# A change to a kernel

A Trainium2 kernel in Tile for eight cores. Each change is traced through the code before it is run; then its result is given, and at the end why.

## The inputs

From the reference program:

~~~python
D_MODEL = 1024
BATCH = 1
SEQ = 512
DEPTH = 1
CONV_DIM = 512
CONV_WIDTH = 31
GLA_HEADS = 4
GLA_DK = 128
GLA_DV = 256
GLA_LOWRANK = 16
GLA_TAU = 16.0
GLA_CHUNK = 64
QK_DIM = GLA_HEADS * GLA_DK
V_DIM = GLA_HEADS * GLA_DV
N_BRANCH = 2
N_GROUPS = 4
EXPERTS_PER_GROUP = 8
N_EXPERTS = N_GROUPS * EXPERTS_PER_GROUP
TOP_K = 2
D_EXPERT = 512
EPS = 1e-6
N_MOD = 6
IN_SIZES = (2 * CONV_DIM, QK_DIM, QK_DIM, V_DIM, V_DIM, GLA_LOWRANK, N_BRANCH * D_MODEL)
IN_DIM = 2 * CONV_DIM + 2 * QK_DIM + 2 * V_DIM + GLA_LOWRANK + N_BRANCH * D_MODEL
kernel_name = "hybrid_conv_gla_hmoe_adaln_block"
_drawn_inputs = setup_float32
def setup_float32(seed: int = 0) -> dict:
    key = jax.random.key(0)
    ks = jax.random.split(key, 32)
    f32 = jnp.float32
    L, D = DEPTH, D_MODEL
    def nrm(k, shape, scale):
        return jax.random.normal(k, shape, f32) * scale
    def gain(k, shape):
        return 1.0 + 0.05 * jax.random.normal(k, shape, f32)
    return {
        "x": jax.random.normal(ks[0], (BATCH, SEQ, D), f32),
        "c": jax.random.normal(ks[1], (BATCH, D), f32),
        "w_ada": nrm(ks[2], (L, D, N_MOD * D), 0.5 * D ** -0.5),
        "b_ada": nrm(ks[3], (L, N_MOD * D), 0.02),
        "g_norm1": gain(ks[4], (L, D)),
        "w_in": nrm(ks[5], (L, D, IN_DIM), D ** -0.5),
        "w_dw": nrm(ks[6], (L, CONV_WIDTH, 1, CONV_DIM), CONV_WIDTH ** -0.5),
        "b_dw": nrm(ks[7], (L, CONV_DIM), 0.02),
        "g_conv_ln": gain(ks[8], (L, CONV_DIM)),
        "b_conv_ln": nrm(ks[9], (L, CONV_DIM), 0.02),
        "w_conv_pw": nrm(ks[10], (L, CONV_DIM, D), CONV_DIM ** -0.5),
        "b_conv_pw": nrm(ks[11], (L, D), 0.02),
        "w_a2": nrm(ks[12], (L, GLA_LOWRANK, QK_DIM), GLA_LOWRANK ** -0.5),
        "b_a2": nrm(ks[13], (L, QK_DIM), 0.02),
        "g_gla_norm": gain(ks[14], (L, V_DIM)),
        "w_gla_o": nrm(ks[15], (L, V_DIM, D), V_DIM ** -0.5),
        "w_out": nrm(ks[16], (L, D, D), D ** -0.5),
        "g_norm2": gain(ks[17], (L, D)),
        "w_router_g": nrm(ks[18], (L, D, N_GROUPS), D ** -0.5),
        "b_router_g": nrm(ks[19], (L, N_GROUPS), 0.01),
        "w_router_e": nrm(ks[20], (L, D, N_EXPERTS), D ** -0.5),
        "b_router_e": nrm(ks[21], (L, N_EXPERTS), 0.01),
        "w1": nrm(ks[22], (L, N_EXPERTS, D, D_EXPERT), D ** -0.5),
        "w3": nrm(ks[23], (L, N_EXPERTS, D, D_EXPERT), D ** -0.5),
        "w2": nrm(ks[24], (L, N_EXPERTS, D_EXPERT, D), D_EXPERT ** -0.5),
        "w_ada_f": nrm(ks[25], (D, 2 * D), 0.5 * D ** -0.5),
        "b_ada_f": nrm(ks[26], (2 * D,), 0.02),
        "g_final": gain(ks[27], (D,)),
    }
def setup_float32(seed=0):
    import zlib
    import numpy as np
    out = dict(_drawn_inputs(seed))
    spreads = {}
    factors = {'b_ada': 3.148,
     'g_norm1': 4.174,
     'b_dw': 8.0,
     'g_conv_ln': 6.823,
     'b_conv_ln': 23.778,
     'b_conv_pw': 23.677,
     'b_a2': 8.0,
     'g_gla_norm': 7.477,
     'g_norm2': 3.353,
     'b_router_g': 8.0,
     'b_router_e': 31.064}
    for name, (base, spread) in spreads.items():
        noise = np.random.default_rng([zlib.crc32(name.encode()), seed]).standard_normal(out[name].shape)
        drawn = base * np.exp(spread * noise) if base else spread * noise
        out[name] = __import__('jax').numpy.asarray(drawn.astype(out[name].dtype))
    for name, factor in factors.items():
        out[name] = (out[name] * factor).astype(out[name].dtype)
    return out
def setup_inputs():
    return {k: jnp.asarray(v).astype(jnp.bfloat16) for k, v in setup_float32(0).items()}
~~~

## The kernel

This version passes the check below. Parts that the changes do not touch are left out, as marked.

~~~python
import numpy as np
import concourse.bass as bass
import concourse.tile as tile
from concourse import mybir
F32, F16, BF = mybir.dt.float32, mybir.dt.float16, mybir.dt.bfloat16
AF = mybir.ActivationFunctionType
OP = mybir.AluOpType
G8 = [list(range(8))]
ALL = ("core_a", "core_b", "hbm")
D, S, CAP = 1024, 512, 64
EPS = 1e-6
def input_shard_spec():
    return {
        "c": (None, ALL),
        "w_ada": (None, ALL, None),
        "w_ada_f": (ALL, None),
        "w_dw": (None, None, None, ALL),
        "b_dw": (None, ALL),
        "g_conv_ln": (None, ALL),
        "b_conv_ln": (None, ALL),
        "w_conv_pw": (None, None, ALL),
        "b_conv_pw": (None, ALL),
# ... lines 23 to 29 left out
    }
def _pack(cols, dt):
    off, parts, o = {}, [], 0
    for k, v in cols.items():
        off[k] = (o, v.shape[1])
        o += v.shape[1]
        parts.append(v)
    return np.concatenate(parts, 1).astype(dt), off
def _consts():
# ... lines 39 to 51 left out
    a = {
# ... lines 53 to 62 left out
        "pos": np.tile((np.arange(64)[:, None] < np.arange(64)[None, :]) * 1.0, (2, 2)),
        "iota": np.tile(np.arange(1, CAP + 1)[None, :], (128, 1)),
# ... lines 65 to 70 left out
class Pin:
    def __init__(self, eng, tc):
        self._e, self._tc = eng, tc
    def __getattr__(self, n):
        f = getattr(self._e, n)
        def g(*a, **k):
            r = f(*a, **k)
            if hasattr(r, "ins"):
                self._tc.keep_in_program_order(r)
            return r
        return g
def kernel(tc: tile.TileContext, ins: dict, outs: list) -> None:
    nc = tc.nc
    V, A, T, P, SP = (Pin(e, tc) for e in (nc.vector, nc.scalar, nc.tensor, nc.gpsimd, nc.sync))
# ... lines 85 to 97 left out
    ):
        def t(shape, dt, name, tag=None, bufs=1):
            return sb.tile(shape, dt, name=name, tag=tag or name, bufs=bufs)
        def tmp(name, p=128, dt=F32):
            return sb.tile([p, 512], dt, name=name, tag="tmp", bufs=8)
        def ps(shape, dt=F32, name="p"):
            return pp.tile(shape, dt, name=name, tag="ps", bufs=8)
        loads = []
        def after(load, what):
            tc.add_manual_dep(load.ins, what.ins.name, mybir.DependencyInfo(mybir.DependencyClass.Sync, mybir.DependencyReason.DATA), reason="order of exchanges and loads")
        def ld(out_, in_, window=4):
            r_ = SP.dma_start(out=out_, in_=in_)
            if window and len(loads) >= window:
                tc.add_manual_dep(r_.ins, loads[-window].ins.name, mybir.DependencyInfo(mybir.DependencyClass.Sync, mybir.DependencyReason.DATA), reason="paced")
            if window:
                loads.append(r_)
            return r_
# ... lines 115 to 119 left out
        yr = [oga[:, 4 * i:4 * i + 4].rearrange("p a (b f) -> p (a b) f", b=2).bitcast(BF) for i in range(2)]
        u2a = t([128, 8, 512], F16, "u2a")
        u2r = u2a[:]
# ... lines 123 to 141 left out
        dm = t([1, 1], F32, "dm")
        def table(func):
            A.activation(out=dm[:], in_=eps[0:1], func=func)
        V.memset(eps[:], EPS)
# ... lines 146 to 151 left out
        w_in = ins["w_in"]
        def win(c0, n):
            return w_in[0, :, bass.ds(c0, n)].rearrange("(k p) f -> p k f", p=128)
        wqk = t([128, 8, 256], BF, "wqk", tag="w2_1")
        wv = t([128, 8, 256], BF, "wv", tag="w3_1")
        wcr = t([128, 2, 8, 128], BF, "wcr")
# ... lines 158 to 168 left out
        P.dma_start(out=vt[8:9, :], in_=ins["g_gla_norm"][:, :])
        P.dma_start(out=vt[9:10, :], in_=ins["b_conv_pw"][:, :])
        for n_, k_ in enumerate(("b_dw", "g_conv_ln", "b_conv_ln")):
            P.dma_start(out=vt[10 + n_:11 + n_, :].rearrange("o (t f) -> o t f", t=2), in_=ins[k_].unsqueeze(1).to_broadcast([1, 2, 64]) if hasattr(ins[k_], "unsqueeze") else ins[k_][:, :].unsqueeze(1).to_broadcast([1, 2, 64]))
        P.dma_start(out=vt[16:32, 0:64], in_=ins["w_dw"][0, 0:31:2, 0, :])
        P.dma_start(out=vt[17:32, 64:128], in_=ins["w_dw"][0, 1:31:2, 0, :])
        cc_cm = tc.collective(replica_groups=G8, shared_outs=[x_[:] for x_ in shared], sems=16)
        cc = cc_cm.__enter__()
        sems = iter(cc.sems)
        def gather(dst, src, pat):
            s = next(sems)
            inc = cc.remote_dma_broadcast_einops(dst, src, remote_sem=s, repeat=pat)
            cc.wait_inc(s, inc, acquire=[dst])
        def a2a(dst, src, pat):
            s = next(sems)
            inc = cc.remote_dma_broadcast_einops(dst, src, remote_sem=s, rearrange=pat)
            cc.wait_inc(s, inc, acquire=[dst])
        wz = ps([128, 512], name="wz")
        def warm(n):
            for _ in range(n):
                T.matmul(wz[:], lhsT=ident, rhs=cA[:, 0:512], start=True, stop=True)
        warm(6)
        th = t([128, 1], F32, "cth")
        A.activation(out=th[:], in_=csb[:], func=AF.Tanh, scale=0.5)
        ch = t([128, 1], F32, "chalf")
        V.tensor_scalar(out=ch[:], in0=csb[:], scalar1=0.5, scalar2=None, op0=OP.mult)
        ca = t([128, 1], F32, "ca")
        V.scalar_tensor_tensor(out=ca[:], in0=th[:], scalar=1.0, in1=ch[:], op0=OP.add, op1=OP.mult)
        ca32 = t([128, 32], F16, "ca32")
        V.tensor_copy(out=ca32[:], in_=ca[:].to_broadcast([128, 32]))
        ARS = AF.Abs_reciprocal_sqrt
        def mod_partial(wt, dst, eng=None):
            pm = ps([128, 512], name="pm")
            for j in range(4):
                last = T.matmul(pm[32 * j:32 * j + 32, :], lhsT=ca32[:], rhs=wt[:, 512 * j:512 * j + 512], start=True, stop=True, tile_position=(0, 32 * j))
            if eng is V:
                V.tensor_copy(out=dst, in_=pm[:])
            else:
                A.copy(out=dst, in_=pm[:])
            return last
# ... lines 209 to 215 left out
        nrm = lambda a, b: A.activation(out=rsx[:, a:b], in_=ssx[:, a:b], func=ARS, scale=1.0 / D, bias=eps[:])
        def norm(i):
            V.tensor_scalar(out=xn[:, i], in0=x_sb[:, i], scalar1=rsx[:, i:i + 1], scalar2=None, op0=OP.mult)
        sq_a(0)
# ... lines 220 to 242 left out
        A.activation(out=xn[:, 1], in_=x_sb[:, 1], func=AF.Copy, scale=rsx[:, 1:2])
# ... lines 244 to 247 left out
        xT = [ps([128, 2, 512], F16, name=f"pt{kk}") for kk in range(4)]
        def transposes(i):
            for k in range(8):
                T.transpose(xT[k // 2][:, k % 2, 128 * i:128 * i + 128], xn[:, i, 128 * k:128 * k + 128], ident)
# ... lines 252 to 255 left out
        A.copy(out=vT[:], in_=pvt[:])
# ... lines 257 to 271 left out
        V.scalar_tensor_tensor(out=A1[:].rearrange("p (j i) -> p j i", j=2), in0=pv[:, 2:4, :], scalar=1.0, in1=g1s.rearrange("p (j i) -> p j i", j=2), op0=OP.add, op1=OP.mult)
        V.tensor_copy(out=sh1[:].rearrange("p (j i) -> p j i", j=2), in_=pv[:, 0:2, :])
# ... lines 274 to 280 left out
        V.tensor_scalar(out=lgh[:, 0:2], in0=vT[:, 11:13], scalar1=0.5, scalar2=None, op0=OP.mult)
        V.tensor_scalar(out=lgh[:, 2:3], in0=vT[:, 11:12], scalar1=-0.5, scalar2=None, op0=OP.mult)
        V.tensor_scalar(out=gh[:], in0=ggl, scalar1=0.5, scalar2=None, op0=OP.mult)
# ... lines 284 to 297 left out
        w2t = [None] * 4
        def ld1(tile_, w, e):
            src = ins[w][0, e].rearrange("(k p) f -> p k f", p=128)
            k_, f_ = src.shape[1:]
            for j in range(k_):
                for c in range(0, f_, 512):
                    ld(tile_[:, j, c:c + 512], src[:, j, c:c + 512], 7)
# ... lines 305 to 318 left out
        for hf in range(2):
# ... lines 320 to 329 left out
        w2t[0] = t([128, 4, 1024], BF, "w2_0b", tag="w2_0")
        ld1(w2t[0], "w2", 0)
        w2t[1] = t([128, 4, 1024], BF, "w2_1b", tag="w2_1")
# ... lines 333 to 341 left out
        w2t[2] = t([128, 4, 1024], BF, "w2_2b", tag="w2_2")
        ld1(w2t[2], "w2", 2)
        w2t[3] = t([128, 4, 1024], BF, "w2_3b", tag="w2_3")
        ld1(w2t[3], "w2", 3)
        expert_loads = loads[-96:]
        def projT(w, c0, name, order=range(8), mid=None):
            p_ = ps([128, 512], name=name)
            for n_, k in enumerate(order):
                T.matmul(p_[:], lhsT=w[:, k, c0:c0 + 128], rhs=uT[:, k], start=(n_ == 0), stop=(n_ == 7))
                if n_ == 3 and mid is not None:
                    mid()
            return p_
        pq = projT(wqk, 0, "pq", (0, 4, 1, 2, 5, 3, 6, 7))
        pa = ps([128, 512], name="pa1")
        for kk in range(2):
            for j in range(4):
                T.matmul(pa[32 * j:32 * j + 32, :], lhsT=wa1p[:, 2 * j + kk, :], rhs=uT[:, 2 * j + kk], start=(kk == 0), stop=(kk == 1), tile_position=(0, 32 * j))
        a1 = t([128, 512], F16, "a1")
        table(AF.Softplus)
        A.activation(out=a1[:], in_=pa[:], func=AF.Identity, bias=kA["e16"])
        pg = ps([128, 4, 128], name="pg")
        ls = t([128, 4, 128], F16, "ls")
        def decay_logits():
            for i in range(4):
                T.matmul(pg[:, i], lhsT=a1[:, 128 * i:128 * i + 128], rhs=wa2f[:], start=True, stop=True)
        pc = projT(wcg, 0, "pc", mid=decay_logits)
        A.activation(out=ls[:], in_=pg[:], func=AF.Softplus, scale=-1.0)
        table(AF.Exp)
        sg = tmp("sg", 64)
        A.activation(out=sg[:], in_=pc[64:128, :], func=AF.Tanh, scale=0.5)
        V.scalar_tensor_tensor(out=zp[0:64, 30:542], in0=sg[:], scalar=1.0, in1=pc[0:64, :], op0=OP.add, op1=OP.mult)
        dg = t([128, 16, 64], F16, "dg")
        P.tensor_tensor(out=dg[:], in0=kA["dident"].unsqueeze(1).to_broadcast([128, 16, 64]), in1=vT[:, 16:32].unsqueeze(2).to_broadcast([128, 16, 64]), op=OP.mult)
        P.tensor_copy(out=zp[64:128, 31:543], in_=zp[0:64, 30:542])
# ... lines 376 to 390 left out
        V.tensor_copy(out=bsm[:], in_=pb[:, :, 63:64])
        c2s = (slice(0, 2), slice(2, 4))
        for c2 in c2s:
            V.tensor_tensor(out=bc[:, c2], in0=pb[:, c2], in1=bsm[:, c2].to_broadcast([128, 2, 128]), op=OP.subtract)
            V.tensor_scalar(out=bc[:, c2], in0=bc[:, c2], scalar1=40.0, scalar2=-40.0, op0=OP.min, op1=OP.max)
        el = tmp("el")[:, 0:384].rearrange("p (c i) -> p c i", c=3)
        A.activation(out=e1[:, 0:2], in_=bc[:, 0:2], func=AF.Exp)
        A.activation(out=e2[:, 0:2], in_=bc[:, 0:2], func=AF.Exp, scale=-1.0)
        A.activation(out=el, in_=prv[:], func=AF.Exp)
        A.activation(out=e1[:, 2:4], in_=bc[:, 2:4], func=AF.Exp)
        A.activation(out=e2[:, 2:4], in_=bc[:, 2:4], func=AF.Exp, scale=-1.0)
        A.activation(out=em[:, 0].unsqueeze(2), in_=bsm[:], func=AF.Exp)
        A.activation(out=em[:, 1].unsqueeze(2), in_=pb[:, :, 127:128], func=AF.Exp)
        pz = ps([128, 256], name="pz")
        for m in range(16):
            for th_ in range(2):
                T.matmul(pz[64 * th_:64 * th_ + 64, :], lhsT=dg[:, m, :], rhs=zp[:, 2 * m + 256 * th_:2 * m + 256 * th_ + 256], start=(m == 0), stop=(m == 15), tile_position=(0, 64 * th_))
        pkt = ps([128, 3, 128], name="pkt")
        for i in range(3):
            for k in range(8):
                T.matmul(pkt[:, i], lhsT=uT[:, k, 128 * i:128 * i + 128], rhs=wqk[:, k, 128:256], start=(k == 0), stop=(k == 7))
        klt = t([128, 3, 128], F16, "klt")
        for c2 in c2s:
            V.scalar_tensor_tensor(out=qe[:, c2], in0=pq3[:, c2], scalar=128 ** -0.5, in1=e1[:, c2], op0=OP.mult, op1=OP.mult)
            V.tensor_tensor(out=ke[:, c2], in0=pk3[:, c2], in1=e2[:, c2], op=OP.mult)
        zc = t([128, 256], F16, "zc")
        A.activation(out=zc[:], in_=pz[:], func=AF.Identity, scale=0.5, bias=bdw)
        zq = t([128, 256], BF, "zq")
        A.activation(out=zq[:], in_=zc[:], func=AF.Square)
        V.tensor_tensor(out=klt[:], in0=pkt[:], in1=el, op=OP.mult)
# ... lines 421 to 424 left out
        V.tensor_tensor(out=aT[:], in0=pat[:], in1=kA["mask"].unsqueeze(1).to_broadcast([128, 4, 128]), op=OP.mult)
        pl = [ps([64, 256], name=f"pl{th_}") for th_ in range(2)]
        for si, zs in enumerate((zc, zq)):
            for th_ in range(2):
                T.matmul(pl[th_][32 * si:32 * si + 32, :], lhsT=kA["mean"][64 * th_:64 * th_ + 64, :], rhs=zs[64 * th_:64 * th_ + 64, :], start=True, stop=True, tile_position=(64 * th_, 32 * si))
        lns = t([64, 512], F16, "lns")
        for th_ in range(2):
# ... lines 432 to 434 left out
        P.tensor_copy(out=idb[:], in_=ident)
        iotaM = t([128, CAP, 32], F16, "iotaM")
        P.tensor_copy(out=iotaM[:], in_=kA["iota"].unsqueeze(2).to_broadcast([128, CAP, 32]))
        v = t([128, 4, 256], F16, "v")
        for i2 in range(2):
# ... lines 440 to 444 left out
        for g in range(3):
            mod_partial(wa2x[:, 2048 * g:2048 * g + 2048] if g < 2 else waf, msr[:, g], A if g == 1 else V)
        gather(modr2[:], msr[0:128:32], "R p g f -> S (R p g) f")
        pst = ps([128, 4, 2], name="pst")
# ... lines 449 to 452 left out
        for i in range(3):
            T.matmul(pu[:, i] if i < 2 else pu2[:], lhsT=klt[:, i], rhs=v[:, i], start=True, stop=True)
        Ss = tmp("Ss")[:].rearrange("p (c i) -> p c i", c=2)
        Ts = [tmp(f"Ts{i}")[:, 0:256] for i in range(3)]
# ... lines 457 to 459 left out
        A.copy(out=st[:], in_=pst[:])
        V.tensor_copy(out=u0, in_=pu[:, 0])
        I32 = mybir.dt.int32
        va, ny, nb = (t([128, 4], F32, n_) for n_ in ("va", "ny", "nb"))
        y8 = t([128, 8], F16, "y8")
        muv, ex2 = st[:, :, 0], st[:, :, 1]
        P.tensor_tensor(out=va[:], in0=muv, in1=muv, op=OP.mult)
        P.tensor_tensor(out=va[:], in0=ex2, in1=va[:], op=OP.subtract)
        P.tensor_scalar(out=va[:], in0=va[:], scalar1=0.0, scalar2=EPS, op0=OP.max, op1=OP.add)
        V.tensor_scalar(out=ny[:].bitcast(I32), in0=va[:].bitcast(I32), scalar1=1, scalar2=None, op0=OP.logical_shift_right)
        V.tensor_scalar(out=ny[:].bitcast(I32), in0=ny[:].bitcast(I32), scalar1=-1, scalar2=0x5F3759DF, op0=OP.mult, op1=OP.add)
        for it in range(2):
            P.tensor_tensor(out=nb[:], in0=ny[:], in1=ny[:], op=OP.mult)
            P.tensor_tensor(out=nb[:], in0=nb[:], in1=va[:], op=OP.mult)
            P.tensor_scalar(out=nb[:], in0=nb[:], scalar1=-0.5, scalar2=1.5, op0=OP.mult, op1=OP.add)
            P.tensor_tensor(out=ny[:] if it < 1 else y8[:, 0:4], in0=ny[:], in1=nb[:], op=OP.mult)
        P.tensor_tensor(out=y8[:, 4:8], in0=muv, in1=y8[:, 0:4], op=OP.mult)
        A.activation(out=Ts[0], in_=pu[:, 0], func=AF.Copy, scale=emm[:, 1:2])
        V.scalar_tensor_tensor(out=Ss[:, 0], in0=u0, scalar=eml[:, 1:2], in1=pu[:, 1], op0=OP.mult, op1=OP.add)
        A.activation(out=Ts[1], in_=Ss[:, 0], func=AF.Copy, scale=emm[:, 2:3])
        V.scalar_tensor_tensor(out=Ss[:, 1], in0=Ss[:, 0], scalar=eml[:, 2:3], in1=pu2[:], op0=OP.mult, op1=OP.add)
        A.activation(out=Ts[2], in_=Ss[:, 1], func=AF.Copy, scale=emm[:, 3:4])
        pr = projT(wr_, 0, "pr")
        ths = tmp("ths")
        A.activation(out=ths[:], in_=pr[:], func=AF.Tanh, scale=0.5)
        sr = tmp("sr")
        V.scalar_tensor_tensor(out=sr[:], in0=ths[:], scalar=1.0, in1=pr[:], op0=OP.add, op1=OP.mult)
        po = [ps([128, 4, 128], name=f"po{h_}") for h_ in range(2)]
        plm = ps([128, 2, 256], name="plm")
        def po_half(h_):
            hs_ = slice(128 * h_, 128 * h_ + 128)
            for i in range(4):
                if h_ == 1 and i == 2:
                    ln_rows()
                T.matmul(po[h_][:, i], lhsT=v[:, i, hs_], rhs=aT[:, i], start=True, stop=(i == 0))
                if i > 0:
                    T.matmul(po[h_][:, i], lhsT=Ts[i - 1][:, hs_], rhs=qe[:, i], start=False, stop=True)
        def ln_rows():
            for si in range(2):
                for i in range(4):
                    th_ = i // 2
                    T.matmul(plm[64 * th_:64 * th_ + 64, si, 128 * (i % 2):128 * (i % 2) + 128], lhsT=ident[0:8, 4 * si + i:4 * si + i + 1].to_broadcast([8, 64]), rhs=yT[:], start=True, stop=True, tile_position=(0, 64 * th_))
        po_half(0)
        warm(1)
# ... lines 504 to 506 left out
        A.copy(out=yT[:], in_=pyT[:])
# ... lines 508 to 511 left out
        A.activation(out=o2[:, 0], in_=po[0].rearrange("p c i -> p (c i)"), func=AF.Square)
        A.activation(out=o2[:, 1], in_=po[1].rearrange("p c i -> p (c i)"), func=AF.Square)
        zn = t([128, 256], F16, "zn")
        zb = t([128, 256], F16, "zb")
        V.scalar_tensor_tensor(out=zn[:], in0=zc[:], scalar=lgh[:, 0:1], in1=plm[:, 0], op0=OP.mult, op1=OP.mult)
        V.scalar_tensor_tensor(out=zn[:], in0=plm[:, 1], scalar=lgh[:, 2:3], in1=zn[:], op0=OP.mult, op1=OP.add)
        V.tensor_scalar(out=zb[:], in0=zn[:], scalar1=lgh[:, 1:2], scalar2=None, op0=OP.add)
        V.tensor_tensor(out=ogf[:], in0=po[0].rearrange("p c i -> p (c i)"), in1=sr[:], op=OP.mult)
        tz = t([128, 256], F16, "tz")
        A.activation(out=tz[:], in_=zn[:], func=AF.Tanh, bias=lgh[:, 1:2])
        table(ARS)
        zz = t([128, 256], F16, "zz")
        V.scalar_tensor_tensor(out=zz[:], in0=tz[:], scalar=1.0, in1=zb[:], op0=OP.add, op1=OP.mult)
        gather(zall, zz[:], "R p f -> S p R f")
        pss = ps([128, 512], name="pss")
# ... lines 527 to 530 left out
        for th_ in range(2):
            cs = slice(256 * th_, 256 * th_ + 256)
            A.activation(out=rsb[:, cs], in_=pss[:, cs], func=ARS, scale=1.0 / 256, bias=eps[:])
            V.scalar_tensor_tensor(out=og[:, th_], in0=ogf[:, cs], scalar=gh[:], in1=rsb[:, cs], op0=OP.mult, op1=OP.mult)
            gather(ogr[th_], og[:, th_], "R p f -> S p R f")
        table(AF.Tanh)
        mhl = t([64, 512], F16, "mhl", tag="a1")
        P.memset(mhl[:], 0.0)
# ... lines 539 to 541 left out
        V.tensor_copy(out=mhl[0:12, :], in_=pvs[0:12, :])
        V.tensor_tensor(out=mhl[32:44, :], in0=pvs[0:12, :], in1=mhl[0:12, :], op=OP.subtract)
        gt = []
        for b in (1, 0):
            pgt = projT(wgt, 128 * b, "pgt")
            tg = tmp(f"tg{b}")
            A.activation(out=tg[:], in_=pgt[:], func=AF.Tanh, scale=0.5)
            g_ = t([128, 512], F16, f"gt{b}")
            V.tensor_scalar(out=g_[:], in0=tg[:], scalar1=0.5, scalar2=0.5, op0=OP.mult, op1=OP.add)
            gt.insert(0, g_)
        vecs = {}
        vnames = ["ga1", "sh2", "sc2", "ga2", "shf", "scf"]
        def mod_vec(n, gain=False):
            vi = vnames.index(n)
            def rows(dst, lhs, rhs):
                for hf in range(2):
                    T.matmul(dst[64 * hf:64 * hf + 64, :], lhsT=lhs(hf), rhs=rhs, start=True, stop=True, tile_position=(0, 64 * hf))
            pm = ps([128, 512], name="pvec")
            rows(pm, lambda hf: kA["selv"][0:64, 2 * vi + hf:2 * vi + hf + 1].to_broadcast([64, 64]), mhl[:])
            vecs[n] = t([128, 512], F32, "v_" + n)
            A.copy(out=vecs[n][:], in_=pm[:])
            if gain:
                q = 16 if n == "sc2" else 18
                pg_ = ps([128, 512], name="pgn")
                rows(pg_, lambda hf: ident[0:20, q + hf:q + hf + 1].to_broadcast([20, 64]), b16[:])
                V.scalar_tensor_tensor(out=vecs[n][:], in0=vecs[n][:], scalar=1.0, in1=pg_[:], op0=OP.add, op1=OP.mult)
        mm1 = tmp("mm1")
        mm2 = tmp("mm2")
# ... lines 570 to 572 left out
        for r in range(8):
            for th_ in range(2):
                T.matmul(pyc[th_][:], lhsT=wpw[64 * th_:64 * th_ + 64, r, :], rhs=zall[64 * th_:64 * th_ + 64, r], start=(r == 0), stop=(r == 7), tile_position=(64 * th_, 0))
        for th_, c2 in enumerate(halves):
            V.scalar_tensor_tensor(out=mm1[:, c2], in0=pyc[th_][:], scalar=bpw, in1=gt[0][:, c2], op0=OP.add, op1=OP.mult)
        warm(2)
        for th_, c2 in enumerate(halves):
            pyg = ps([128, 256], name="pyg")
            for r in range(8):
                T.matmul(pyg[:], lhsT=wgo[:, r, :], rhs=ogr[th_][:, r], start=(r == 0), stop=(r == 7))
            V.tensor_tensor(out=mm2[:, c2], in0=pyg[:], in1=gt[1][:, c2], op=OP.mult)
            V.tensor_tensor(out=mT[:, c2], in0=mm1[:, c2], in1=mm2[:, c2], op=OP.add)
        a2a(mTr[:], mT[:].rearrange("p (s f) -> p s f", s=8), "R p S f -> S p R f")
        table(ARS)
        mod_vec("ga1")
# ... lines 588 to 595 left out
        V.tensor_copy(out=shT[:, 0].rearrange("p (r j) -> p r j", r=2), in_=shv)
        V.tensor_tensor(out=shT[:, 1].rearrange("p (r j) -> p r j", r=2), in0=shv, in1=shT[:, 0].rearrange("p (r j) -> p r j", r=2), op=OP.subtract)
# ... lines 598 to 603 left out
        V.tensor_copy(out=lgc[:], in_=plc[:])
        py = ps([128, 512], name="py")
        for k in range(8):
            for hf in range(2):
                T.matmul(py[64 * hf:64 * hf + 64, :], lhsT=mTr[:, k], rhs=wo[k // 4][:, k % 4, 512 * hf:512 * hf + 512], start=(k == 0), stop=(k == 7), tile_position=(0, 64 * hf))
        h = t([128, 512], F32, "h", tag="junk")
        u2 = t([128, 512], F16, "u2")
        sq2 = t([128, 2], F32, "sq2")
        pr2 = ps([128, 1], name="prr")
        for i, cs in enumerate(halves):
            V.tensor_tensor(out=h[:, cs], in0=py[:, cs], in1=vecs["ga1"][:, cs], op=OP.mult)
            V.tensor_tensor(out=h[:, cs], in0=h[:, cs], in1=xo[:, cs], op=OP.add)
            A.activation(out=junk2[:, cs], in_=h[:, cs], func=AF.Square, accum_out=sq2[:, i:i + 1])
            T.matmul(pr2[:], lhsT=kB["pair"], rhs=sq2[:, i:i + 1], start=(i == 0), stop=(i == 1))
# ... lines 618 to 624 left out
        A.copy(out=u2T[:, 0:2], in_=put[:, 0:2])
        rs2 = t([128, 1], F32, "rs2")
        A.activation(out=rs2[:], in_=pr2[:], func=ARS, scale=1.0 / D, bias=eps[:])
        A.copy(out=u2T[:, 2:4], in_=put[:, 2:4])
        table(AF.Exp)
        V.scalar_tensor_tensor(out=u2[:], in0=hs16[:], scalar=rs2[:], in1=vecs["sh2"][:], op0=OP.mult, op1=OP.add)
        gather(u2r, u2[:], "R p f -> S p R f")
        u2_sent = cc.last_trigger
        pl_ = ps([128, 36], name="plg")
        for n_, k in enumerate((0, 4, 1, 5, 2, 6, 3, 7)):
            for half in range(2):
                T.matmul(pl_[64 * half:64 * half + 64, :], lhsT=u2T[:, k % 4, 64 * (k // 4):64 * (k // 4) + 64], rhs=wr[:, k, :], start=(n_ == 0), stop=(n_ == 7), tile_position=(0, 64 * half))
        lg = t([128, 36], F32, "lg")
        V.scalar_tensor_tensor(out=lg[:], in0=pl_[:], scalar=rs2[:], in1=lgc[:], op0=OP.mult, op1=OP.add)
        gm = t([128, 8], F32, "gm")
        V.tensor_reduce(out=gm[:, 0:1], in_=lg[:, 0:4], axis=mybir.AxisListType.X, op=OP.max)
        bigm = t([128, 4], F32, "bigm")
        V.tensor_scalar(out=bigm[:], in0=lg[:, 0:4], scalar1=gm[:, 0:1], scalar2=-1e30, op0=OP.is_lt, op1=OP.mult)
        lem = t([128, 4, 8], F32, "lem")
        V.tensor_tensor(out=lem[:], in0=lg[:, 4:36].rearrange("p (g e) -> p g e", g=4), in1=bigm[:].unsqueeze(2).to_broadcast([128, 4, 8]), op=OP.add)
        V.tensor_scalar(out=gm[:, 1:2], in0=gm[:, 0:1], scalar1=-1.0, scalar2=None, op0=OP.mult)
        lemf = lem[:].rearrange("p g e -> p (g e)")
        mx = t([128, 8], F32, "mx")
        V.max(out=mx[:], in_=lemf)
        eg = t([128, 4], F32, "eg")
        A.activation(out=eg[:], in_=lg[:, 0:4], func=AF.Exp, bias=gm[:, 1:2], accum_out=gm[:, 2:3])
        nv = t([128, 1], F32, "nv")
        V.tensor_scalar(out=nv[:], in0=mx[:, 0:1], scalar1=-1.0, scalar2=None, op0=OP.mult)
        ee = t([128, 32], F32, "ee")
        A.activation(out=ee[:], in_=lemf, func=AF.Exp, bias=nv[:])
        den = t([128, 3], F32, "den")
        em2 = t([128, 32], F32, "em2")
        V.scalar_tensor_tensor(out=em2[:], in0=lemf, scalar=mx[:, 1:2], in1=ee[:], op0=OP.is_ge, op1=OP.mult, accum_out=den[:, 0:1])
        V.tensor_tensor(out=den[:, 1:2], in0=den[:, 0:1], in1=gm[:, 2:3], op=OP.mult)
        V.reciprocal(out=den[:, 2:3], in_=den[:, 1:2])
        comb = t([128, 32], F32, "comb")
        V.tensor_scalar(out=comb[:], in0=em2[:], scalar1=den[:, 2:3], scalar2=None, op0=OP.mult)
        a2a(cbr[:], comb[:].rearrange("p (s e) -> p s e", s=8), "R p S e -> S p R e")
        after(expert_loads[41], u2_sent)
        after(expert_loads[42], cc.last_trigger)
        g2s = t([128, 2, 2, 256], F16, "g2s")
        for hf in range(2):
            pg2 = ps([128, 2, 256], name="pg2")
            c_ = 2 * vnames.index("ga2") + hf
            T.matmul(pg2.rearrange("p a b -> p (a b)"), lhsT=kA["selv"][0:64, c_:c_ + 1].to_broadcast([64, 128]), rhs=mhl[:], start=True, stop=True)
            A.copy(out=g2s[:, :, hf], in_=pg2[:])
        mod_vec("shf")
        mod_vec("scf", True)
        hh = t([128, 2, 512], BF, "hh", tag="qe")
        P.tensor_copy(out=hh[:, 0], in_=h[:])
        P.tensor_tensor(out=hh[:, 1], in0=h[:], in1=hh[:, 0], op=OP.subtract)
        warm(9)
        cbf = cbr[:].rearrange("p r e -> p (r e)")
        mk = t([128, 32], F16, "mk")
        V.tensor_scalar(out=mk[:], in0=cbf, scalar1=0.0, scalar2=None, op0=OP.is_gt)
        ppos = ps([128, 32], name="ppos")
        T.matmul(ppos[:], lhsT=kA["pos"][0:64, :], rhs=mk[0:64, :], start=True, stop=False)
        for r in range(1, 8):
            T.matmul(ppos[:, 4 * r:32], lhsT=ones[0:64, :], rhs=mk[0:64, 0:32 - 4 * r], start=False, stop=(r == 7))
        posm = t([128, 32], F16, "posm")
        V.scalar_tensor_tensor(out=posm[:], in0=ppos[:], scalar=1.0, in1=mk[:], op0=OP.add, op1=OP.mult)
        Pm = t([128, CAP, 32], F16, "Pm", tag="uT")
        warm(4)
        for rg in (slice(0, 16), slice(16, 32)):
            V.tensor_tensor(out=Pm[:, :, rg], in0=iotaM[:, :, rg], in1=posm[:, rg].unsqueeze(1).to_broadcast([128, CAP, 16]), op=OP.is_equal)
        c16r = t([128, 32], F16, "c16r")
        V.tensor_copy(out=c16r[:], in_=cbf)
        Pw = t([128, 32, CAP], F16, "Pw", tag="iotaM")
        Pr = Pm[:].rearrange("p s (r e) -> p r e s", r=8)
        pcn = ps([1, 32], name="pcn")
        T.matmul(pcn[:], lhsT=ones[0:64, 0:1], rhs=mk[0:64, :], start=True, stop=True)
        cn4 = t([1, 4], F32, "cn4")
        cni = t([1, 1], mybir.dt.int32, "cni")
        V.tensor_reduce(out=cn4[:], in_=pcn[:].rearrange("p (r e) -> p e r", r=8), axis=mybir.AxisListType.X, op=OP.add)
        V.tensor_reduce(out=cni[:], in_=cn4[:], axis=mybir.AxisListType.X, op=OP.max)
        P.tensor_tensor(out=Pw[:], in0=Pm[:].rearrange("p s c -> p c s"), in1=c16r[:].unsqueeze(2).to_broadcast([128, 32, CAP]), op=OP.mult)
        Pwr = Pw[:].rearrange("p (r q j) s -> p r q (j s)", r=8, q=2)
        xg = t([128, 8, 256], F16, "xg", tag="wcr")
        for q in range(4):
            px = [ps([128, 256], name=f"px{hf}") for hf in range(2)]
            for r in range(8):
                for hf in range(2):
                    T.matmul(px[hf][:], lhsT=u2r[64 * hf:64 * hf + 64, r, 128 * q:128 * q + 128], rhs=Pr[64 * hf:64 * hf + 64, r], start=(r == 0), stop=(r == 7), tile_position=(64 * hf, 0))
            V.tensor_copy(out=xg[:, q], in_=px[0][:])
            A.copy(out=xg[:, 4 + q], in_=px[1][:])
        hid = t([128, 4, 4, 64], F16, "hid", tag="v")
        ye = t([128, 2, 2, 2, 256], BF, "ye")
        PT = t([128, 2, 8, 64], F16, "PT", tag="dg")
        def up(e):
            ph = ps([128, 2, 4, 64], name="ph")
            for a_, wt in ((0, w1t[e]), (1, w3t[e])):
                for f in range(4):
                    for k in range(8):
                        T.matmul(ph[:, a_, f], lhsT=wt[:, k, 128 * f:128 * f + 128], rhs=xg[:, k, 64 * e:64 * e + 64], start=(k == 0), stop=(k == 7))
            tt = tmp("tt")[:, 0:256].rearrange("p (f s) -> p f s", f=4)
            sl = tmp("sl")[:, 0:256].rearrange("p (f s) -> p f s", f=4)
            A.activation(out=tt, in_=ph[:, 0], func=AF.Tanh, scale=0.5)
            V.scalar_tensor_tensor(out=sl, in0=tt, scalar=1.0, in1=ph[:, 0], op0=OP.add, op1=OP.mult)
            V.scalar_tensor_tensor(out=hid[:, e], in0=sl, scalar=0.5, in1=ph[:, 1], op0=OP.mult, op1=OP.mult)
        def overflow():
            with tc.If(most > CAP):
                with tc.For_i(CAP, most, CAP):
                    V.tensor_scalar(out=posm[:], in0=posm[:], scalar1=float(-CAP), scalar2=None, op0=OP.add)
                    posr = posm[:].rearrange("p (r e) -> p r e", r=8)
                    cr = c16r[:].rearrange("p (r e) -> p r e", r=8)
                    for e in range(4):
                        oh = tmp("oh", dt=F16)[:].rearrange("p (r s) -> p r s", r=8)
                        ow = tmp("ow", dt=F16)[:].rearrange("p (r s) -> p r s", r=8)
                        V.tensor_tensor(out=oh, in0=kA["iota"].unsqueeze(1).to_broadcast([128, 8, CAP]), in1=posr[:, :, e:e + 1].to_broadcast([128, 8, CAP]), op=OP.is_equal)
                        V.tensor_tensor(out=ow, in0=oh, in1=cr[:, :, e:e + 1].to_broadcast([128, 8, CAP]), op=OP.mult)
                        xs = tmp("xs", 64)[:].bitcast(F16).rearrange("p (h f) -> p h f", h=2)
                        for hf in range(2):
                            pxo = ps([64, 512], name="pxo")
                            for r in range(8):
                                T.matmul(pxo[:], lhsT=oh[64 * hf:64 * hf + 64, r], rhs=u2r[64 * hf:64 * hf + 64, r], start=(r == 0), stop=(r == 7), tile_position=(64 * hf, 0))
                            V.tensor_copy(out=xs[:, hf], in_=pxo[:])
                        pxt = ps([128, 8, 64], F16, name="pxt")
                        for k in range(8):
                            T.transpose(pxt[:, k], xs[:, k // 4, 128 * (k % 4):128 * (k % 4) + 128], ident[0:64, 0:64])
                        xe = tmp("xe", dt=F16)[:].rearrange("p (k s) -> p k s", k=8)
                        V.tensor_copy(out=xe, in_=pxt[:])
                        pho = [ps([64, 512], name=f"pho{i}") for i in range(2)]
                        for i, wt in enumerate((w1t[e], w3t[e])):
                            for k in range(8):
                                T.matmul(pho[i][:], lhsT=xe[:, k], rhs=wt[:, k, :], start=(k == 0), stop=(k == 7))
                        tt, sl = tmp("tto", 64), tmp("slo", 64)
                        A.activation(out=tt[:], in_=pho[0][:], func=AF.Tanh, scale=0.5)
                        V.scalar_tensor_tensor(out=sl[:], in0=tt[:], scalar=1.0, in1=pho[0][:], op0=OP.add, op1=OP.mult)
                        hs_ = tmp("hso", 64, F16)
                        V.scalar_tensor_tensor(out=hs_[:], in0=sl[:], scalar=0.5, in1=pho[1][:], op0=OP.mult, op1=OP.mult)
                        pht = ps([128, 4, 64], F16, name="pht")
                        for f in range(4):
                            T.transpose(pht[:, f], hs_[:, 128 * f:128 * f + 128], ident[0:64, 0:64])
                        hT = tmp("hTo", dt=F16)[:, 0:256].rearrange("p (f s) -> p f s", f=4)
                        V.tensor_copy(out=hT, in_=pht[:])
                        yo = tmp("yo", 64)[:].bitcast(BF)
                        for hf in range(2):
                            pyo = ps([64, 512], name="pyo")
                            for f in range(4):
                                T.matmul(pyo[:], lhsT=hT[:, f], rhs=w2t[e][:, f, 512 * hf:512 * hf + 512], start=(f == 0), stop=(f == 3))
                            V.tensor_tensor(out=yo[:, 512 * hf:512 * hf + 512].rearrange("p (c x) -> p c x", c=2), in0=pyo[:].rearrange("p (c x) -> p c x", c=2), in1=g2s[0:64, :, hf], op=OP.mult)
                        pwt = ps([64, 8, 64], F16, name="pwt")
                        for r in range(8):
                            T.transpose(pwt[:, r], ow[0:64, r], ident[0:64, 0:64])
                        wT = tmp("wTo", 64, F16)[:].rearrange("p (r s) -> p r s", r=8)
                        V.tensor_copy(out=wT, in_=pwt[:])
                        for r in range(8):
                            pso = ps([128, 2, 256], name="pso")
                            for hf in range(2):
                                T.matmul(pso[64 * hf:64 * hf + 64].rearrange("p a b -> p (a b)"), lhsT=wT[:, r], rhs=yo[:, 512 * hf:512 * hf + 512], start=True, stop=True, tile_position=(0, 64 * hf))
                            V.tensor_tensor(out=ypt[:, :, r], in0=ypt[:, :, r], in1=pso[:], op=OP.add)
        def down(q):
            for c2 in range(2):
                pe_ = ps([128, 2, 256], name="pye")
                for f in range(4):
                    for j in range(2):
                        e = 2 * q + j
                        w_ = w2t[e][:, f].rearrange("p (h c x) -> p c h x", h=2, c=2)[:, c2]
                        T.matmul(pe_[64 * j:64 * j + 64], lhsT=hid[:, e, f], rhs=w_, start=(f == 0), stop=(f == 3), tile_position=(0, 64 * j))
                V.tensor_tensor(out=ye[:, q, c2], in0=pe_[:], in1=g2s[:, c2], op=OP.mult)
        up(0)
        most = nc.values_load(cni[:], min_val=0, max_val=512)
        up(1)
        up(2)
        ppt = [ps([128, 2, 4, 64], F16, name=f"ppt{i}") for i in range(2)]
        for q in range(2):
            for r in range(8):
                p0 = 64 * (r % 2)
                T.transpose(ppt[r % 2][:, q, r // 2], Pwr[p0:p0 + 64, r, q], ident[p0:p0 + 64, p0:p0 + 64], tile_position=(p0, 0))
        for i in range(2):
            (V.tensor_copy, A.copy)[i](out=PT[:, :, i::2], in_=ppt[i][:])
        up(3)
        down(0)
        down(1)
        h2 = t([128, 512], F32, "h2", tag="ke")
        ypt = t([128, 2, 8, 256], BF, "ypt", tag="uT")
        for c2 in range(2):
            yp = ypt[:, c2]
            for s2 in range(4):
                py_ = ps([128, 2, 256], name="pys")
                for s in range(2):
                    for q in range(2):
                        for hf in range(2):
                            T.matmul(py_[64 * hf:64 * hf + 64, s], lhsT=PT[:, q, 2 * s2 + s], rhs=ye[:, q, c2, hf], start=(q == 0), stop=(q == 1), tile_position=(0, 64 * hf))
                if s2 % 2 == 0:
                    V.tensor_copy(out=yp[:, 2 * s2:2 * s2 + 2], in_=py_[:])
                else:
                    A.copy(out=yp[:, 2 * s2:2 * s2 + 2], in_=py_[:])
        overflow()
        for c2 in range(2):
            a2a(yr[c2], ypt[:, c2], "R p S f -> S p R f")
        table(ARS)
        sqf = t([128, 2], F32, "sqf")
        table(ARS)
        warm(8)
        prf = ps([128, 1], name="prf")
        for c2 in range(2):
            cs = slice(256 * c2, 256 * c2 + 256)
            pyt = ps([128, 256], name="pyt")
            for i in range(2):
                T.matmul(pyt[:], lhsT=idb[:], rhs=hh[:, i, cs], start=(i == 0), stop=False)
            for r in range(8):
                T.matmul(pyt[:], lhsT=idb[:], rhs=yr[c2][:, r], start=False, stop=(r == 7))
            A.activation(out=junk2[:, cs], in_=pyt[:], func=AF.Square, accum_out=sqf[:, c2:c2 + 1])
            V.tensor_tensor(out=h2[:, cs], in0=pyt[:], in1=vecs["scf"][:, cs], op=OP.mult)
        for c2 in range(2):
            T.matmul(prf[:], lhsT=kB["pair"], rhs=sqf[:, c2:c2 + 1], start=(c2 == 0), stop=(c2 == 1))
        rsf = t([128, 1], F32, "rsf")
        A.activation(out=rsf[:], in_=prf[:], func=ARS, scale=1.0 / D, bias=eps[:])
        for c2 in range(2):
            cs = slice(256 * c2, 256 * c2 + 256)
            fin = t([128, 256], BF, "fin", bufs=2)
            V.scalar_tensor_tensor(out=fin[:], in0=h2[:, cs], scalar=rsf[:], in1=vecs["shf"][:, cs], op0=OP.mult, op1=OP.add)
            gather(fr[c2], fin[:], "R p f -> S p R f")
            for hf in range(2):
                eng = (SP, A)[hf]
                eng.dma_start(out=out[0].rearrange("(r p) f -> p r f", p=64)[:, :, 512 * hf + 256 * c2:512 * hf + 256 * c2 + 256], in_=fr[c2][64 * hf:64 * hf + 64])
        cc_cm.__exit__(None, None, None)
~~~

## The check

Each version is built for the chip and then run in the instruction-level simulator with its race detector on. The run must end, and the outputs must be finite and agree with the reference within bounds. A version can fail by a data race, a semaphore race, a deadlock, NaN or inf, wrong values, a read of memory that it has not written, or a refusal by the build. The simulator fills memory that was never written with NaN and refuses most reads of bytes that still belong to an earlier tile. Tile gives a tile its slot at its first write; tiles of one tag take their slots in the order in which the code first writes them, while other ready work may be reordered; a deadlock over slots is found when the kernel is built.

## Change 1, to the kernel above

~~~diff
--- before.py
+++ after.py
@@ -656,12 +656,12 @@
         em2 = t([128, 32], F32, "em2")
         V.scalar_tensor_tensor(out=em2[:], in0=lemf, scalar=mx[:, 1:2], in1=ee[:], op0=OP.is_ge, op1=OP.mult, accum_out=den[:, 0:1])
         V.tensor_tensor(out=den[:, 1:2], in0=den[:, 0:1], in1=gm[:, 2:3], op=OP.mult)
-        V.reciprocal(out=den[:, 2:3], in_=den[:, 1:2])
+        recip = V.reciprocal(out=den[:, 2:3], in_=den[:, 1:2])
         comb = t([128, 32], F32, "comb")
         V.tensor_scalar(out=comb[:], in0=em2[:], scalar1=den[:, 2:3], scalar2=None, op0=OP.mult)
         a2a(cbr[:], comb[:].rearrange("p (s e) -> p s e", s=8), "R p S e -> S p R e")
-        after(expert_loads[41], u2_sent)
-        after(expert_loads[42], cc.last_trigger)
+        after(expert_loads[46], u2_sent)
+        after(expert_loads[47], recip)
         g2s = t([128, 2, 2, 256], F16, "g2s")
         for hf in range(2):
             pg2 = ps([128, 2, 256], name="pg2")
@@ -723,10 +723,17 @@
             V.scalar_tensor_tensor(out=hid[:, e], in0=sl, scalar=0.5, in1=ph[:, 1], op0=OP.mult, op1=OP.mult)
         def overflow():
             with tc.If(most > CAP):
+                V.memset(ypx[:], 0.0)
                 with tc.For_i(CAP, most, CAP):
                     V.tensor_scalar(out=posm[:], in0=posm[:], scalar1=float(-CAP), scalar2=None, op0=OP.add)
                     posr = posm[:].rearrange("p (r e) -> p r e", r=8)
                     cr = c16r[:].rearrange("p (r e) -> p r e", r=8)
+                    banks = [ps([128, 512], name=f"ob{i}") for i in range(5)]
+                    turn = [0]
+                    def bank(p, dt=F32):
+                        turn[0] += 1
+                        bk = banks[turn[0] % 5]
+                        return (bk[:] if dt is F32 else bk[:].bitcast(dt))[0:p]
                     for e in range(4):
                         oh = tmp("oh", dt=F16)[:].rearrange("p (r s) -> p r s", r=8)
                         ow = tmp("ow", dt=F16)[:].rearrange("p (r s) -> p r s", r=8)
@@ -734,45 +741,46 @@
                         V.tensor_tensor(out=ow, in0=oh, in1=cr[:, :, e:e + 1].to_broadcast([128, 8, CAP]), op=OP.mult)
                         xs = tmp("xs", 64)[:].bitcast(F16).rearrange("p (h f) -> p h f", h=2)
                         for hf in range(2):
-                            pxo = ps([64, 512], name="pxo")
+                            pxo = bank(64)
                             for r in range(8):
-                                T.matmul(pxo[:], lhsT=oh[64 * hf:64 * hf + 64, r], rhs=u2r[64 * hf:64 * hf + 64, r], start=(r == 0), stop=(r == 7), tile_position=(64 * hf, 0))
-                            V.tensor_copy(out=xs[:, hf], in_=pxo[:])
-                        pxt = ps([128, 8, 64], F16, name="pxt")
+                                T.matmul(pxo, lhsT=oh[64 * hf:64 * hf + 64, r], rhs=u2r[64 * hf:64 * hf + 64, r], start=(r == 0), stop=(r == 7), tile_position=(64 * hf, 0))
+                            V.tensor_copy(out=xs[:, hf], in_=pxo)
+                        pxt = bank(128, F16)[:, 0:512].rearrange("p (k s) -> p k s", k=8)
                         for k in range(8):
                             T.transpose(pxt[:, k], xs[:, k // 4, 128 * (k % 4):128 * (k % 4) + 128], ident[0:64, 0:64])
                         xe = tmp("xe", dt=F16)[:].rearrange("p (k s) -> p k s", k=8)
-                        V.tensor_copy(out=xe, in_=pxt[:])
-                        pho = [ps([64, 512], name=f"pho{i}") for i in range(2)]
+                        V.tensor_copy(out=xe, in_=pxt)
+                        pho = [bank(64) for i in range(2)]
                         for i, wt in enumerate((w1t[e], w3t[e])):
                             for k in range(8):
-                                T.matmul(pho[i][:], lhsT=xe[:, k], rhs=wt[:, k, :], start=(k == 0), stop=(k == 7))
+                                T.matmul(pho[i], lhsT=xe[:, k], rhs=wt[:, k, :], start=(k == 0), stop=(k == 7))
                         tt, sl = tmp("tto", 64), tmp("slo", 64)
-                        A.activation(out=tt[:], in_=pho[0][:], func=AF.Tanh, scale=0.5)
-                        V.scalar_tensor_tensor(out=sl[:], in0=tt[:], scalar=1.0, in1=pho[0][:], op0=OP.add, op1=OP.mult)
+                        A.activation(out=tt[:], in_=pho[0], func=AF.Tanh, scale=0.5)
+                        V.scalar_tensor_tensor(out=sl[:], in0=tt[:], scalar=1.0, in1=pho[0], op0=OP.add, op1=OP.mult)
                         hs_ = tmp("hso", 64, F16)
-                        V.scalar_tensor_tensor(out=hs_[:], in0=sl[:], scalar=0.5, in1=pho[1][:], op0=OP.mult, op1=OP.mult)
-                        pht = ps([128, 4, 64], F16, name="pht")
+                        V.scalar_tensor_tensor(out=hs_[:], in0=sl[:], scalar=0.5, in1=pho[1], op0=OP.mult, op1=OP.mult)
+                        pht = bank(128, F16)[:, 0:256].rearrange("p (k s) -> p k s", k=4)
                         for f in range(4):
                             T.transpose(pht[:, f], hs_[:, 128 * f:128 * f + 128], ident[0:64, 0:64])
                         hT = tmp("hTo", dt=F16)[:, 0:256].rearrange("p (f s) -> p f s", f=4)
-                        V.tensor_copy(out=hT, in_=pht[:])
+                        V.tensor_copy(out=hT, in_=pht)
                         yo = tmp("yo", 64)[:].bitcast(BF)
                         for hf in range(2):
-                            pyo = ps([64, 512], name="pyo")
+                            pyo = bank(64)
                             for f in range(4):
-                                T.matmul(pyo[:], lhsT=hT[:, f], rhs=w2t[e][:, f, 512 * hf:512 * hf + 512], start=(f == 0), stop=(f == 3))
-                            V.tensor_tensor(out=yo[:, 512 * hf:512 * hf + 512].rearrange("p (c x) -> p c x", c=2), in0=pyo[:].rearrange("p (c x) -> p c x", c=2), in1=g2s[0:64, :, hf], op=OP.mult)
-                        pwt = ps([64, 8, 64], F16, name="pwt")
+                                T.matmul(pyo, lhsT=hT[:, f], rhs=w2t[e][:, f, 512 * hf:512 * hf + 512], start=(f == 0), stop=(f == 3))
+                            V.tensor_tensor(out=yo[:, 512 * hf:512 * hf + 512].rearrange("p (c x) -> p c x", c=2), in0=pyo.rearrange("p (c x) -> p c x", c=2), in1=g2s[0:64, :, hf], op=OP.mult)
+                        pwt = bank(64, F16)[:, 0:512].rearrange("p (k s) -> p k s", k=8)
                         for r in range(8):
                             T.transpose(pwt[:, r], ow[0:64, r], ident[0:64, 0:64])
                         wT = tmp("wTo", 64, F16)[:].rearrange("p (r s) -> p r s", r=8)
-                        V.tensor_copy(out=wT, in_=pwt[:])
+                        V.tensor_copy(out=wT, in_=pwt)
                         for r in range(8):
-                            pso = ps([128, 2, 256], name="pso")
+                            pso = bank(128).rearrange("p (a b) -> p a b", a=2)
                             for hf in range(2):
                                 T.matmul(pso[64 * hf:64 * hf + 64].rearrange("p a b -> p (a b)"), lhsT=wT[:, r], rhs=yo[:, 512 * hf:512 * hf + 512], start=True, stop=True, tile_position=(0, 64 * hf))
-                            V.tensor_tensor(out=ypt[:, :, r], in0=ypt[:, :, r], in1=pso[:], op=OP.add)
+                            V.tensor_tensor(out=ypt[:, 0, r], in0=ypt[:, 0, r], in1=pso[:, 0], op=OP.add)
+                            V.tensor_tensor(out=ypx[:, r], in0=ypx[:, r], in1=pso[:, 1], op=OP.add)
         def down(q):
             for c2 in range(2):
                 pe_ = ps([128, 2, 256], name="pye")
@@ -798,6 +806,8 @@
         down(1)
         h2 = t([128, 512], F32, "h2", tag="ke")
         ypt = t([128, 2, 8, 256], BF, "ypt", tag="uT")
+        ypx = t([128, 8, 256], BF, "ypx", tag="wcr")
+        P.memset(ypx[:, 0, 0:1], 0.0)
         for c2 in range(2):
             yp = ypt[:, c2]
             for s2 in range(4):
@@ -810,9 +820,12 @@
                     V.tensor_copy(out=yp[:, 2 * s2:2 * s2 + 2], in_=py_[:])
                 else:
                     A.copy(out=yp[:, 2 * s2:2 * s2 + 2], in_=py_[:])
-        overflow()
-        for c2 in range(2):
-            a2a(yr[c2], ypt[:, c2], "R p S f -> S p R f")
+            if c2 == 0:
+                overflow()
+            else:
+                with tc.If(most > CAP):
+                    V.tensor_tensor(out=yp, in0=yp, in1=ypx[:], op=OP.add)
+            a2a(yr[c2], yp, "R p S f -> S p R f")
         table(ARS)
         sqf = t([128, 2], F32, "sqf")
         table(ARS)
~~~

### Trace

1. The hunks in order.
 - Hunk 1: `recip` names the reciprocal's instruction. The waits move from `expert_loads[41]`/`[42]` to `[46]`/`[47]`; the second now waits on `recip` instead of the comb trigger. It touches the SP queue and Tile's semaphores.
 - Hunk 2: `V.memset(ypx[:], 0.0)` inside the If; five `[128, 512]` F32 tiles of tag "ps" per loop body, and a rotating `bank(p, dt)`.
 - Hunk 3: `pxo`, `pxt`, `pho`, `pht`, `pyo`, `pwt`, `pso` become views of those banks. The add into `ypt[:, :, r]` splits into `ypt[:, 0, r]` and `ypx[:, r]`.
 - Hunk 4: `ypx`, `[128, 8, 256]` BF, tag "wcr", with a one-element GpSimd memset.
 - Hunk 5: `overflow()` moves inside the c2 loop after c2 = 0. For c2 = 1 a second `tc.If(most > CAP)` adds `ypx`. Each `a2a` follows its own half.

2. Can the moved load waits form a cycle? `after(load, what)` makes the load wait for `what`. `expert_loads` is the last 96 loads; `ld1` makes 8 per tile (w1/w3: 8 rows × 1 piece; w2: 4 × 2), so 12 tiles. Indices 40 to 47 are one tile, number 5. Before, load 40 already ran without an exchange wait, so that tile's slot had to be free then; loads 42 to 47 write the same slot and ask for no new one. Load 48 was behind 42 in the SP order and now is behind 47. The old load 42 waited for the comb trigger, which needs `comb`, which needs `recip`; a program that ended shows `recip` needs no load from 42 on, and therefore none from 47 on. Likewise `u2_sent` needed none from 41 on. The pacing only points at earlier loads. No cycle arises. Which tile is number 5 is in lines left out, but the argument does not need it.

3. Is `recip` usable as an object with `.ins`? `Pin.__getattr__` returns `r`, and tests `hasattr(r, "ins")`; `ld` uses `r_.ins` from the same wrapper. Removing the comb-trigger wait takes no data protection away: the loads write expert weight tiles, while the trigger reads `comb`. Slot releases remain Tile's own dependencies.

4. Does `ypx` land on live bytes? Tag "wcr" has one slot. `wcr` is 2·8·128·2 = 4096 bytes per partition, `xg` 8·256·2 = 4096, `ypx` 8·256·2 = 4096, so no growth. `xg` is last read in `up(3)`, which is called before `down(0)` and before `P.memset(ypx[:, 0, 0:1], 0.0)`. `overflow` reads `u2r`, never `xg`. The GpSimd memset waits for the matmuls of `up(3)`, which wait for nothing of GpSimd that comes after. Its operand is SBUF, legal. It also gives the slot outside the If, so neither If has to allocate it.

5. Does every read of `ypx` find written bytes? On a core with most ≤ 64, neither If runs and nobody reads it. With most = 100: the first If runs, `V.memset` fills all 2048 elements, the loop adds into `ypx[:, r]` for r = 0..7, and the second If, on the same register value, reads `ypx[:]`. The only unconditional write covers one element, but all reads lie under the same condition as the full memset. The memset stands before the For_i, so a second trip (most = 150: starts 64 and 128) does not erase the first trip's sums.

6. PSUM space. "ps" has 8 slots of one bank. `wz` is written from the first `warm(6)` and used again by `warm(8)` after the loop, so it holds one. `ppt`, `ph`, `pye` tiles are read before, and the four `pys` of c2 = 0 are evacuated. Five banks need five of the remaining seven. Each bank tile is 512·4 = 2048 bytes, exactly one bank. All five are used: turns 1..5 take banks 1, 2, 3, 4, 0.

7. Rotation by hand. One expert takes 2 + 1 + 2 + 1 + 2 + 1 + 8 = 17 turns.
 - e = 0: `pxo` banks 1, 2; `pxt` 3; `pho` 4, 0; `pht` 1; `pyo` 2, 3; `pwt` 4; `pso` 0, 1, 2, 3, 4, 0, 1, 2.
 - e = 1 begins at turn 18, bank 3, last used by `pso` r = 3 (turn 13), already read by both adds.
 - e = 3 begins at turn 52 (bank 2) and ends at turn 68 (bank 3).
 Are any two views live in one bank? Only `pho` keeps two at once, banks 4 and 0; for e = 1 they are turns 21 and 22, banks 1 and 2. Always adjacent, never equal. `pho[0]` is read by both ScalarE and VectorE, but `sl` needs `tt`, so those reads are ordered.

8. Could two TensorE writes of different row tiles meet in one bank? The two `pxo` halves sit at rows 0 and 64, in adjacent banks. Every reuse of a bank has a VectorE read between, which Tile orders after the earlier writes and before the next. The Trainium skill's PSUM page makes this hazard one of concurrent accesses; here a semaphore chain T → V → T separates them. The two `pso` matmuls at columns 0 and 64 use different quadrants, both with `start=True`, so neither clears the other's bits.

9. Shapes and types. `bk[:].bitcast(F16)` is `[128, 1024]`; `[0:128]`, then `[:, 0:512]`, then "p (k s)" with k = 8 gives `[128, 8, 64]`. `pht` takes 256 → `[128, 4, 64]`; `pwt` `[64, 8, 64]`. Transposes write runs of 64 two-byte elements from 128-byte boundaries, so the page's pair rule puts each in place. VectorE reads F16 from PSUM, which is allowed. `bank(64)` matmuls fill all 512 columns before they are read. Stale content cannot enter: each group begins with `start=True`, and a transpose overwrites.

10. Values. `pso` columns are (a b) with a = c2, from `yo`'s "(c x)". `pso[:, 0]` goes to `ypt[:, 0, r]`, `pso[:, 1]` to `ypx[:, r]`; both `[128, 256]`, one PSUM and one SBUF input. At c2 = 0 only `ypt[:, 0]` exists, and only that half is touched. At c2 = 1 the four copies fill `yp`, then `yp + ypx` completes it. The sum is merely rounded in a different order in bf16, by an amount like the previous version's repeated bf16 adds.

11. Is something needed later destroyed by running `overflow` first? c2 = 1 reads `PT` and `ye[:, q, 1]`. The overflow body writes `posm`, tmp tiles, banks, `ypt[:, 0]`, `ypx`. `PT` has tag "dg" and `ye` its own, so both survive. `posm` has no later reader. tmp use is unchanged.

12. Exchanges. Can `a2a(yr[0])` with a second If behind it hang? The send reads `ypt[:, 0]`; the c2 = 1 copies and add write `ypt[:, 1]`, disjoint. `yr[0]` and `yr[1]` are `oga[:, 0:4]` and `oga[:, 4:8]`, last read by the `pyg` matmuls before `mT`'s exchange, and a peer cannot reach this send without later data from this core. The count and order of exchanges stay the same. The loop with its semaphore reset lies before the first send; the second If has no loop. How the builder places the acquire wait around an If is not printed.

13. Weighing. No step ends in a fault. The riskiest access is the read of `ypx[:]` in the second If; it is closed by `V.memset(ypx[:], 0.0)` under the identical condition `most > CAP`. The residual risk is how an outstanding exchange behaves across the second If. The forecast is that the version will pass.

Verdict before the run: it passes the check (chance of passing: 80 in 100).

### Result

The version passed the check.

## Why change 1 passed

A near version deadlocked:

~~~text
concourse.bass_interp.DeadlockException: Deadlock detected!
Tile pxo_1572 (needed by I-1552, BassTileConditionalBlock from kernel.py::725) is waiting for a slot of tag 'ps' of pool 'ps' (bufs=8); only 1 of that tag's slots is held (by wz_152), but this control-flow block can't start until as many are free as its body uses.
If the tiles on a line above must be live at the same time, raise bufs= for their tag or give some of them another tag.
Core 0, ins I-2091, InstRemoteDMABroadcastHostgenTriggerAnt from kernel.py::184 deadlocked waiting for instruction I-2069, InstTensorTensor from kernel.py::77 to complete in instruction I-2091
[cut]
~~~

From that version to this one:

~~~diff
--- before.py
+++ after.py
@@ -729,4 +729,10 @@
                     posr = posm[:].rearrange("p (r e) -> p r e", r=8)
                     cr = c16r[:].rearrange("p (r e) -> p r e", r=8)
+                    banks = [ps([128, 512], name=f"ob{i}") for i in range(5)]
+                    turn = [0]
+                    def bank(p, dt=F32):
+                        turn[0] += 1
+                        bk = banks[turn[0] % 5]
+                        return (bk[:] if dt is F32 else bk[:].bitcast(dt))[0:p]
                     for e in range(4):
                         oh = tmp("oh", dt=F16)[:].rearrange("p (r s) -> p r s", r=8)
@@ -736,40 +742,40 @@
                         xs = tmp("xs", 64)[:].bitcast(F16).rearrange("p (h f) -> p h f", h=2)
                         for hf in range(2):
-                            pxo = ps([64, 512], name="pxo")
+                            pxo = bank(64)
                             for r in range(8):
-                                T.matmul(pxo[:], lhsT=oh[64 * hf:64 * hf + 64, r], rhs=u2r[64 * hf:64 * hf + 64, r], start=(r == 0), stop=(r == 7), tile_position=(64 * hf, 0))
-                            V.tensor_copy(out=xs[:, hf], in_=pxo[:])
-                        pxt = ps([128, 8, 64], F16, name="pxt")
+                                T.matmul(pxo, lhsT=oh[64 * hf:64 * hf + 64, r], rhs=u2r[64 * hf:64 * hf + 64, r], start=(r == 0), stop=(r == 7), tile_position=(64 * hf, 0))
+                            V.tensor_copy(out=xs[:, hf], in_=pxo)
+                        pxt = bank(128, F16)[:, 0:512].rearrange("p (k s) -> p k s", k=8)
                         for k in range(8):
                             T.transpose(pxt[:, k], xs[:, k // 4, 128 * (k % 4):128 * (k % 4) + 128], ident[0:64, 0:64])
                         xe = tmp("xe", dt=F16)[:].rearrange("p (k s) -> p k s", k=8)
-                        V.tensor_copy(out=xe, in_=pxt[:])
-                        pho = [ps([64, 512], name=f"pho{i}") for i in range(2)]
+                        V.tensor_copy(out=xe, in_=pxt)
+                        pho = [bank(64) for i in range(2)]
                         for i, wt in enumerate((w1t[e], w3t[e])):
                             for k in range(8):
-                                T.matmul(pho[i][:], lhsT=xe[:, k], rhs=wt[:, k, :], start=(k == 0), stop=(k == 7))
+                                T.matmul(pho[i], lhsT=xe[:, k], rhs=wt[:, k, :], start=(k == 0), stop=(k == 7))
                         tt, sl = tmp("tto", 64), tmp("slo", 64)
-                        A.activation(out=tt[:], in_=pho[0][:], func=AF.Tanh, scale=0.5)
-                        V.scalar_tensor_tensor(out=sl[:], in0=tt[:], scalar=1.0, in1=pho[0][:], op0=OP.add, op1=OP.mult)
+                        A.activation(out=tt[:], in_=pho[0], func=AF.Tanh, scale=0.5)
+                        V.scalar_tensor_tensor(out=sl[:], in0=tt[:], scalar=1.0, in1=pho[0], op0=OP.add, op1=OP.mult)
                         hs_ = tmp("hso", 64, F16)
-                        V.scalar_tensor_tensor(out=hs_[:], in0=sl[:], scalar=0.5, in1=pho[1][:], op0=OP.mult, op1=OP.mult)
-                        pht = ps([128, 4, 64], F16, name="pht")
+                        V.scalar_tensor_tensor(out=hs_[:], in0=sl[:], scalar=0.5, in1=pho[1], op0=OP.mult, op1=OP.mult)
+                        pht = bank(128, F16)[:, 0:256].rearrange("p (k s) -> p k s", k=4)
                         for f in range(4):
                             T.transpose(pht[:, f], hs_[:, 128 * f:128 * f + 128], ident[0:64, 0:64])
                         hT = tmp("hTo", dt=F16)[:, 0:256].rearrange("p (f s) -> p f s", f=4)
-                        V.tensor_copy(out=hT, in_=pht[:])
+                        V.tensor_copy(out=hT, in_=pht)
                         yo = tmp("yo", 64)[:].bitcast(BF)
                         for hf in range(2):
-                            pyo = ps([64, 512], name="pyo")
+                            pyo = bank(64)
                             for f in range(4):
-                                T.matmul(pyo[:], lhsT=hT[:, f], rhs=w2t[e][:, f, 512 * hf:512 * hf + 512], start=(f == 0), stop=(f == 3))
-                            V.tensor_tensor(out=yo[:, 512 * hf:512 * hf + 512].rearrange("p (c x) -> p c x", c=2), in0=pyo[:].rearrange("p (c x) -> p c x", c=2), in1=g2s[0:64, :, hf], op=OP.mult)
-                        pwt = ps([64, 8, 64], F16, name="pwt")
+                                T.matmul(pyo, lhsT=hT[:, f], rhs=w2t[e][:, f, 512 * hf:512 * hf + 512], start=(f == 0), stop=(f == 3))
+                            V.tensor_tensor(out=yo[:, 512 * hf:512 * hf + 512].rearrange("p (c x) -> p c x", c=2), in0=pyo.rearrange("p (c x) -> p c x", c=2), in1=g2s[0:64, :, hf], op=OP.mult)
+                        pwt = bank(64, F16)[:, 0:512].rearrange("p (k s) -> p k s", k=8)
                         for r in range(8):
                             T.transpose(pwt[:, r], ow[0:64, r], ident[0:64, 0:64])
                         wT = tmp("wTo", 64, F16)[:].rearrange("p (r s) -> p r s", r=8)
-                        V.tensor_copy(out=wT, in_=pwt[:])
+                        V.tensor_copy(out=wT, in_=pwt)
                         for r in range(8):
-                            pso = ps([128, 2, 256], name="pso")
+                            pso = bank(128).rearrange("p (a b) -> p a b", a=2)
                             for hf in range(2):
                                 T.matmul(pso[64 * hf:64 * hf + 64].rearrange("p a b -> p (a b)"), lhsT=wT[:, r], rhs=yo[:, 512 * hf:512 * hf + 512], start=True, stop=True, tile_position=(0, 64 * hf))
~~~

The place that could most easily have broken is PSUM room for the conditional block. Now `banks = [ps([128, 512], name=f"ob{i}") for i in range(5)]` is the body's only request of tag "ps". `wz` holds one of eight slots, seven remain, five suffice.

The near version asked `ps(...)` for each of `pxo`, `pxt`, `pho`, `pht`, `pyo`, `pwt` and `pso`. Its message gives the deciding rule: only `wz_152` is held, but the block "can't start until as many are free as its body uses". That body therefore wanted all eight (inferred; no count is printed).

The kernel before the change had the same per-call tiles. There only `warm(8)` still needed `wz`, and no new "ps" tile stood between `overflow()` and it, so those matmuls could run ahead and free `wz` (likely; not run separately). With `overflow()` at `c2 == 0`, the second half's `pys` tiles follow it. Same-tag first writes keep code order, and the `T` stream is kept in program order, so `warm(8)` stays behind `pys`, behind the block, while `wz` stays held: a cycle. The trigger named in the message is a waiter further down.

`ypx` is safe through `V.memset(ypx[:], 0.0)` under the same `most > CAP` as its later read.

On a chip. No chip run of this version is shown, and a pass in the simulator leaves that open.

The trace in hindsight. The forecast was right. Step 6 decided it: "five of the remaining seven" is exactly the margin that the near version lacked, though the step did not see that the moved block puts the second half's `pys` between itself and `warm(8)`, which pins `wz`. The recount holds: 17 turns per expert, turn 18 on bank 3, turn 68 on bank 3, 4096 bytes each for `wcr`, `xg` and `ypx`.

Step 12 rested partly on left-out lines, for `oga` and `ogr`. Its doubt about the second If closes: the declared wait holds later accesses of `yr[0]` on this core, and that If touches only `ypt` and `ypx`. Step 2's missing tile identity did not matter.

To carry over. When a conditional block that allocates rotating PSUM tiles moves ahead of further tiles of its tag, count the slots its body takes against those held by tiles used again later, and check whether those later uses can still run before the block.
